# A change to a kernel

A Trainium2 kernel in raw Bass. Each change is traced through the code before it is run; then its result is given, and at the end why.

## The inputs

From the reference program:

~~~python
D_MODEL = 1024
BATCH = 1
SEQ = 256
DEPTH = 1
RET_WIDTH = D_MODEL
RET_HEADS = 8
RET_HEAD_DIM = RET_WIDTH // RET_HEADS
RET_CHUNK = 128
ROPE_BASE = 10000.0
LRU_WIDTH = D_MODEL
LRU_BLOCKS = 8
LRU_BLOCK_DIM = LRU_WIDTH // LRU_BLOCKS
LRU_C = 8.0
CONV_WIDTH = 4
MIX_WIDTH = RET_WIDTH + LRU_WIDTH
IN_SPLITS = (RET_WIDTH, 2 * RET_WIDTH, 3 * RET_WIDTH, 4 * RET_WIDTH, 4 * RET_WIDTH + LRU_WIDTH)
IN_WIDTH = 4 * RET_WIDTH + 2 * LRU_WIDTH
NORM_EPS = 1e-6
DEPTH_2 = 2
CTX_LEN = 256
GRID_W = 64
N_BRANCH = 3
BRANCH_W = D_MODEL // 2
HEAD_DIM = 64
ML_HEADS = 4
ML_HEAD_DIM = BRANCH_W // ML_HEADS
ML_CHUNK = 64
GQA_HEADS = BRANCH_W // HEAD_DIM
GQA_KV_HEADS = 2
GQA_GROUP = GQA_HEADS // GQA_KV_HEADS
NA_HEADS = BRANCH_W // HEAD_DIM
NA_WIN_R = 8
NA_WIN_C = 16
Q_BLOCK = 128
ROPE_THETA = 10000.0
FFN_DIM = ((8 * D_MODEL // 3 + 127) // 128) * 128
CONV_K = 3
EPS = 1e-6
IN_SPLITS_2 = tuple(sum(IN_SIZES[:i + 1]) for i in range(len(IN_SIZES) - 1))
def setup_inputs(seed=0):
    out = dict(first_inputs(seed))
    for name, value in second_inputs(seed + 1).items():
        if name != "x":
            out[name + "_2"] = value
    return out
def setup_inputs(seed=0):
    import zlib
    import numpy as np
    out = dict(_drawn_inputs(seed))
    spreads = {}
    factors = {'conv_b': 2.829,
     'gate_a_b': 34.225,
     'gate_x_b': 23.445,
     'g_post_ffn_2': 2.762,
     'g_ml_out_2': 3.097,
     'g_q_2': 8.0,
     'g_k_2': 8.0,
     'na_rpb_2': 25.557,
     'conv_b_2': 5.458}
    for name, (base, spread) in spreads.items():
        noise = np.random.default_rng([zlib.crc32(name.encode()), seed]).standard_normal(out[name].shape)
        drawn = base * np.exp(spread * noise) if base else spread * noise
        out[name] = jnp.asarray(drawn.astype(out[name].dtype))
    for name, factor in factors.items():
        out[name] = (out[name] * factor).astype(out[name].dtype)
    return out
~~~

## The kernel

This version passes the check below. Parts that the changes do not touch are left out, as marked.

~~~python
from contextlib import ExitStack
import numpy as np
import concourse.bass as bass
from concourse import mybir
F32 = mybir.dt.float32
F32R = mybir.dt.float32r
ACT = mybir.ActivationFunctionType
ALU = mybir.AluOpType
AX = mybir.AxisListType
P = 128
D = 1024
KD = D // P
T = 256
NT = T // P
TT = 2 * T
COLS = 512
KP = 2
RING = 4
# ... lines 19 to 25 left out
AH = 8
HD = 64
BW = 512
FF = 2816
FB = FF // P
GRID = 64
# ... lines 32 to 63 left out
def chunk(name, l, first, end, tiles=KD):
    return [(name, l, c, k) for c in range(first, end) for k in range(0, tiles, KP)]
def stream():
    out = chunk("w_in", 0, 0, 12)
    for first, end in ((KD, 2 * KD), (0, KD // 2), (KD // 2, KD)):
        for c in range(2):
            out += [("w_out", 0, c, k) for k in range(first, end, KP)]
    for l in range(LAYERS):
        out += chunk("w_in_2", l, 0, 9)
        for b in range(3):
            for half in range(2):
                out += chunk("w_in_2", l, 9 + 2 * b + half, 10 + 2 * b + half)
                out += chunk("w_branch", l, 2 * b + half, 2 * b + half + 1, BW // P)
        out += chunk("w_out_2", l, 0, 2)
# ... lines 78 to 83 stand in the diff
FIRST_DOWN = stream().index(("w_down", 0, 0, 0))
FIRST_UP = stream().index(("w_up", 0, 0, 0))
def mod_after():
    at = [3, 3, 8, 10, 12, 15, 20, 21, 23, 26, 28, 36, 37, 41, 42, 46]
    for half in range(6):
        first = FIRST_MERGE + 6 * half
        at += [first + 4 + i for i in range(4)] if half < 4 else [first + 3 + i // 2 for i in range(8)]
    for c in range(FB // 2):
        at += [FIRST_UP + 4 * c + 5 + i for i in range(2 if c < 8 else 4)]
    at += [FIRST_DOWN + 4 + 4 * k // 5 for k in range(20)]
    return at
def build(nc, wst, mods_in, c_in, x_in, ctx_in, vec_in, tab_in, rot_in, decay_in, gatew_in, rowg_in, gout_in, bias_in, out, plan,
          planning):
    es = ExitStack()
# ... lines 98 to 104 left out
    w_raw = sb("w_raw", [P, RING, KP * COLS], 48 * KB)
    w_hi = sb("w_hi", [P, RING, KP, COLS], 64 * KB, F32R)
    w_lo = sb("w_lo", [P, RING, KP, COLS], 80 * KB, F32R)
# ... lines 108 to 131 left out
    S = R
# ... lines 133 to 135 left out
    aq = sb("aq", [P, 2 * NT, BW], S)
# ... lines 137 to 195 left out
    raw_loaded = [es.enter_context(nc.semaphore(f"raw_loaded{s}")) for s in range(RING)]
# ... lines 197 to 214 left out
    class Counter:
        def __init__(self, name):
            self.name, self.sem, self.n = name, es.enter_context(nc.semaphore(name)), 0
        def next(self, key):
            self.n += 1
            plan[(self.name, key)] = (self.name, self.n)
            return self.sem, 1
        def at(self, key):
            assert planning or (self.name, key) in plan, (self.name, key)
            name, n = plan.get((self.name, key), (self.name, 1))
# ... lines 225 to 305 left out
    def take(pe, key, pool="rot"):
# ... lines 307 to 311 left out
        plan[("bank", key)] = b, uses[b]
        return bank[b]
    def filled(key):
        b = plan[("bank", key)][0]
        fills[b] += 1
        plan[("filled", key)] = ("bank", b, fills[b], pieces[0])
        return bank_filled[b], 1
    def psum(key):
        return bank[plan.get(("bank", key), (0, 1))[0]]
    def filled_at(key):
        kind, b, n, _ = plan.get(("filled", key), ("bank", 0, 1, 0))
        return bank_filled[b] if kind == "bank" else piece_used, n
    def drained_at(key):
        b, n = plan.get(("bank", key), (0, 1))
# ... lines 326 to 339 left out
    class Steps:
# ... lines 341 to 349 left out
        def drain(self, key):
            b, n = plan.get(("bank", key), (0, 1))
# ... lines 352 to 355 left out
        def mark(self, counter, key):
            plan[(counter.name, key)] = self.at
    A, W = Steps("act_chain"), Steps("dve_chain")
    with nc.Block() as block:
        @block.sync
        def _(sp):
            sp.dma_start(tab[:], tab_in).then_inc(tab_loaded, 16)
            sp.dma_start(vec[:], vec_in).then_inc(vec_loaded, 16)
            after = mod_after()
            m = 0
            for p in range(NPIECES):
                s = p % RING
                if p >= RING:
                    sp.wait_ge(lo0_ready, p - RING + 1)
                    sp.wait_ge(lo1_ready, p - RING + 1)
                sp.dma_start(w_raw[:, s, :], wst[p]).then_inc(raw_loaded[s], 16)
                if p == RING - 1:
                    sp.dma_start(rot[:], rot_in).then_inc(rot_loaded, 16)
                    sp.dma_start(c_rows[:], c_in).then_inc(c_loaded, 16)
                if p == 2 * RING - 1:
                    sp.dma_start(gatew[:], gatew_in).then_inc(gatew_loaded, 16)
                if p == 4 * RING - 1:
                    sp.dma_start(decay[:], decay_in).then_inc(decay_loaded, 16)
                    sp.dma_start(rowg[:], rowg_in).then_inc(rowg_loaded, 16)
                while m < len(after) and after[m] <= p:
# ... lines 381 to 385 left out
        def _(pool):
            def split_lo(i, s, first):
                pool.wait_ge(hi_ready, i * RING + s + 1)
                if not first:
                    pool.wait_ge(piece_used, (i - 1) * RING + s + 1)
                nc.gpsimd.tensor_tensor(w_lo[:, s, 0, :], w_raw[:, s, 0:COLS], w_hi[:, s, 0, :].bitcast(F32),
                                        ALU.subtract).then_inc(lo0_ready, 1)
            for s in range(RING):
                split_lo(0, s, True)
            with pool.Fori(1, NPIECES // RING) as i:
                for s in range(RING):
                    split_lo(i, s, False)
        @block.tensor
        def _(pe):
            def gemm(banks, tiles, x_hi, x_lo, weights_stationary, beside=None, inputs=None,
# ... lines 401 to 405 left out
                order = [([p], banks) for p in range(n - RING if by_bank else n)]
                if by_bank:
                    order += [(range(n - RING, n), [bank_]) for bank_ in banks]
                for some, of in order:
                    for p in some:
                        s = (at + p) % RING
                        pieces[0] = at + p + 1
                        if of[0][0] == banks[0][0]:
# ... lines 414 to 418 left out
                        for key, subs in of:
# ... lines 420 to 430 left out
                            if key == banks[-1][0]:
                                mm.then_inc(piece_used, 1)
                                if p == n - 1 and closes:
                                    plan[("filled", key)] = ("piece", 0, at + n, at + n)
                            elif p == n - 1 and closes:
                                mm.then_inc(*filled(key))
                                b, count = plan[("filled", key)][1:3]
                                plan[("filled", key)] = ("bank", b, count, at + n - RING + 1 if by_bank else at + n)
# ... lines 439 to 445 left out
            def gemm_T(key, xs, x_hi, x_lo, n=4, tiles=KD, **more):
                gemm(blocks_T(key, n, None, xs), tiles, x_hi, x_lo, True, **more)
            def gemm_tok(key, tts, x_hi, x_lo, tiles=KD, cols=COLS, at=0, **more):
                per = 512 // cols
                banks = []
                for g in range(len(tts) // per):
                    banks.append(((key, g), [(slice(j * cols, (j + 1) * cols), slice(at, at + cols),
                                              slice(tts[g * per + j] * P, (tts[g * per + j] + 1) * P)) for j in range(per)]))
                gemm(banks, tiles, x_hi, x_lo, False, **more)
# ... lines 455 to 457 left out
            for g in range(KD // 2):
# ... lines 459 to 463 left out
                mm.then_inc(*filled(("xT", g)))
            xs = slice(0, T)
            def gate(n):
# ... lines 467 to 471 left out
                mm.then_inc(*filled(("gate", n)))
            def ret_scores(h):
# ... lines 474 to 478 left out
                mm.then_inc(*filled(("rs", h)))
            def ret_out(h):
# ... lines 481 to 486 left out
                mm.then_inc(*filled(("ro", h)))
            def ret_turn(h):
# ... lines 489 to 492 left out
                mm.then_inc(*filled(("ry", h)))
# ... lines 494 to 523 left out
            def out_last():
                at = pieces[0]
                for t in range(NT):
                    for c in range(2):
                        key = (("out", c), t)
                        for p in range(2):
# ... lines 530 to 536 left out
                            for kk in range(KP):
                                k = 4 + KP * p + kk
                                for i, (w, x) in enumerate(((w_hi, mix_hi), (w_hi, mix_lo), (w_lo, mix_hi))):
                                    mm = pe.matmul(psum(key)[:], x[:, k, t * P:(t + 1) * P], w[:, n % RING, kk, :],
# ... lines 541 to 543 left out
                        if t == NT - 1:
                            plan[("filled", key)] = ("piece", 0, at + 2 * (c + 1), at + 2 * (c + 1))
                        else:
                            mm.then_inc(*filled(key))
                            b, count = plan[("filled", key)][1:3]
                            plan[("filled", key)] = ("bank", b, count, at + 1)
# ... lines 550 to 572 left out
            def norm_T(l, which, tts):
                for t in tts:
                    pe.wait_ge(*xn_ready.at((l, which, t)))
                for k in range(KD):
# ... lines 577 to 579 left out
                    mm.then_inc(*filled(("nT", l, which, k)))
            def normed(l, which):
                return lambda p: hT_ready.at((l, which, KP * p + KP - 1))
            def spread(l, which, sets):
                pe.wait_ge(*gcol_ready.at((l, which)))
                for s in sets:
                    for half in range(2):
                        ps = take(pe, ("spread", l, which, s, half), "acc")
                        for j in range(4):
                            k = half * 4 + j
                            mm = pe.matmul(ps[:, j * P:(j + 1) * P], gcol[:, k, 1 - s:2 - s].to_broadcast([P, P]),
                                           ident, start=True, stop=True)
                        mm.then_inc(*filled(("spread", l, which, s, half)))
            for l in range(LAYERS):
# ... lines 594 to 599 left out
                norm_T(l, "mix", tts)
                def turn_heads():
                    for t in q_tts:
                        pe.wait_ge(*aq_ready.at((l, t)))
                    for j in range(4):
                        ps = take(pe, ("gqT", l, j))
                        for t in q_tts:
                            mm = pe.transpose(ps[:, t * P:(t + 1) * P], aq[:, t, j * P:(j + 1) * P], ident)
                        mm.then_inc(*filled(("gqT", l, j)))
                    for t in tts:
                        pe.wait_ge(*ak_ready.at((l, t)))
                    for j in range(2):
# ... lines 612 to 614 left out
                        mm.then_inc(*filled(("gkT", l, j)))
                def attention(kind, q_, k_, v_, prob):
                    pe.wait_ge(*drained_at((("nv", l), 3) if kind == "na" else ("gkT", l, 1)))
                    units = [(h, t) for h in range(AH) for t in q_tts]
                    def keys(t):
                        return TT if t >= 2 else T
                    def a_scores(u):
# ... lines 622 to 627 left out
                        mm.then_inc(*filled((kind, "s", l, h, t)))
                    def a_turn(u):
# ... lines 630 to 634 left out
                        mm.then_inc(*filled((kind, "t", l, h, t)))
                    def a_out(u):
# ... lines 637 to 647 left out
                        if h % 2 == 1 and t == q_tts[-1]:
                            mm.then_inc(*filled((kind, "o", l, h // 2)))
# ... lines 650 to 660 left out
                banks = [((("kv", l), g), [(slice(j * T, (j + 1) * T), slice(0, T),
                                           slice((2 * g + j) * P, (2 * g + j + 1) * P)) for j in range(2)])
                         for g in range(2)]
                outs = [(key, take(pe, key), subs, False) for key, subs in banks]
                gkey = ("gates", l)
                outs.append((gkey, take(pe, gkey), [(every, slice(T, T + P), every)], True))
                for p in range(KD // KP):
                    s = pieces[0] % RING
# ... lines 669 to 672 left out
                    pe.wait_ge(*normed(l, "mix")(p))
                    for key, ps, subs, stationary in outs:
# ... lines 675 to 682 left out
                        if p == KD // KP - 1 and key != gkey:
                            mm.then_inc(*filled(key))
                    mm.then_inc(piece_used, 1)
                    if p == KD // KP - 1:
                        plan[("filled", gkey)] = ("piece", 0, pieces[0], pieces[0])
                gemm_tok(("aq", l), q_tts, hT_hi, hT_lo)
# ... lines 689 to 706 left out
                mm.then_inc(*filled(("acol", l)))
                pe.wait_ge(*drained_at((("mv", l), 3)))
                pe.wait_ge(*drained_at(("acol", l)))
                def ml_rows(h):
                    for d in range(2):
# ... lines 712 to 716 left out
                        mm.then_inc(*filled(("mb", l, h, d)))
                def ml_scores(h, s):
# ... lines 719 to 721 left out
                    mm.then_inc(*filled(("ms", l, h, s)))
                def ml_out(h, d):
                    pe.wait_ge(*ml_w_ready.at((l, h)))
                    for g in range(len(q_tts) // 2):
# ... lines 726 to 732 left out
                        mm.then_inc(*filled(("mh", l, h, d, g)))
# ... lines 734 to 750 left out
                def merge(b, beside=None):
                    for half in range(2):
                        gemm_T(("zg", l, b, half), qs, hT_hi, hT_lo, beside=beside)
                        if half == 0:
# ... lines 755 to 757 left out
                        gemm_T(("br", l, b, half), qs, yT_hi, yT_lo, tiles=BW // P, beside=beside)
                def turn_mlstm():
                    pe.wait_ge(*ml_y.at(l))
                    for h in range(MH):
# ... lines 762 to 764 left out
                        mm.then_inc(*filled(("my", l, h)))
# ... lines 766 to 770 left out
                for c in range(2):
                    gemm_tok(("wo", l, c), q_tts, hT_hi, hT_lo, by_bank=c == 1,
                             inputs=None if c else lambda p, l=l: merged_ready.at((l, KP * p + KP - 1)))
                    if c == 0:
                        spread(l, "mix", sets)
# ... lines 776 to 785 left out
        def _(act):
            a = nc.scalar
            def split_hi(upto):
                while hi_done[0] < min(upto, NPIECES):
                    p = hi_done[0]
                    act.wait_ge(raw_loaded[p % RING], 16 * (p // RING + 1))
                    if p >= RING:
                        act.wait_ge(piece_used, p - RING + 1)
                    a.activation(w_hi[:, p % RING].rearrange("p k n -> p (k n)"), w_raw[:, p % RING, :],
                                 ACT.Copy).then_inc(hi_ready, 1)
                    hi_done[0] += 1
            def ahead(key):
                split_hi(plan.get(("filled", key), (0, 0, 0, 0))[3] + RING - 1)
# ... lines 799 to 818 left out
            split_hi(RING)
# ... lines 820 to 848 left out
            def tok(c, dst, func):
                half = slice(0, COLS) if c < 6 else slice(COLS, D)
                for g in range(2):
# ... lines 852 to 854 left out
                    a.activation(dst[:, g, half], psum(key)[:], func).then_inc(*A.drain(key))
# ... lines 856 to 912 left out
            for t in range(NT):
                a.activation(v1[:, t, :], resid[0][:, t, :], ACT.Square, accum_out=ss[:, 56 + t:57 + t]).then_inc(*A.next())
                act.wait_ge(*A.last())
                a.activation(rs[:, 56 + t:57 + t], ss[:, 56 + t:57 + t], ACT.Sqrt, scale=1.0 / D, bias=eps[:])\
                    .then_inc(*A.tell(root_ready, (0, "mix", t)))
# ... lines 918 to 936 left out
            def output(l, which, w, tts, o, junk, gains, nxt):
                for c in range(2):
                    for g, t in enumerate(tts):
# ... lines 940 to 942 left out
                        if c == 0:
                            if which == "mix" and g == 0:
# ... lines 945 to 958 left out
                    if c == 0:
                        if which == "ffn":
                            act.wait_ge(*fT_ready.at((l, FB // 2 - 1)))
                        for s in sorted({t // 2 for t in tts}):
                            for half in range(2):
                                key = ("spread", l, which, s, half)
                                ahead(key)
                                act.wait_ge(*filled_at(key))
                                a.activation(gains[:, s, half * COLS:(half + 1) * COLS], psum(key)[:], ACT.Copy)\
                                    .then_inc(*A.drain(key))
                        A.mark(gain_ready, (l, which))
            for l in range(LAYERS):
# ... lines 971 to 976 left out
                if l == 0:
                    for t in range(2, 4):
                        norm_root(0, "mix", t)
                norm(l, "mix", tts)
# ... lines 981 to 997 left out
                def evac_tok(key, ts, out_of, func=ACT.Copy, beside=None):
                    def evacuate(g, key):
                        dst, src = out_of(ts[g], psum(key))
                        a.activation(dst, src, func).then_inc(*A.drain(key))
                    slots([(key, g) for g in range(len(ts))], evacuate, beside=beside)
                def attention(kind, q_, prob):
                    units = [(h, t) for h in range(AH) for t in q_tts]
# ... lines 1005 to 1071 left out
                for g, t in enumerate(q_tts):
                    key = (("aq", l), g)
                    ahead(key)
                    act.wait_ge(*filled_at(key))
                    a.activation(aq[:, t, :], psum(key)[:], ACT.Copy).then_inc(*A.drain(key))
# ... lines 1077 to 1130 left out
                def merge(b, beside=None):
                    per = 512 // nq
                    for half in range(2):
                        def gate(g, key):
                            if half:
# ... lines 1136 to 1141 left out
                        slots([(("zg", l, b, half), g) for g in range(4 // per)], gate, beside=beside)
# ... lines 1143 to 1145 left out
                        if half == 1 and b < 2:
# ... lines 1147 to 1162 left out
                output(l, "mix", "wo", q_tts, o_mix, junk_mix, gain_mix, (l, "ffn"))
# ... lines 1164 to 1184 left out
                        act.wait_ge(*ffn_prod.at((l, done)))
                        a.activation(fT_hi[:, 2 * done:2 * done + 2, t0:TT], conv[:, 0:2, conv_cols(done)], ACT.Copy)\
                            .then_inc(*A.tell(fT_hi_ready, (l, done)))
                output(l, "ffn", "down", q_tts, o_ffn, junk_ffn, gain_ffn, None if last else (l + 1, "mix"))
            act.wait_ge(out_stored, 32)
        @block.vector
        def _(dve):
            v = nc.vector
            lo_done = [0]
            def split_lo(upto):
                while lo_done[0] < min(upto, NPIECES):
                    p = lo_done[0]
                    dve.wait_ge(hi_ready, p + 1)
# ... lines 1198 to 1205 stand in the diff
            dve.wait_ge(*root_ready.at("b1"))
            v.reciprocal(rs[:, 2:4], rs[:, 0:2]).then_inc(*W.next())
            dve.wait_ge(*W.last())
            for t in range(NT):
                v.tensor_scalar(xn1[:, t, :], resid[1][:, t, :], rs[:, 2 + t:3 + t], None, ALU.mult)\
                    .then_inc(*W.tell(xn_ready, ("b1", t)))
            for g in range(KD // 2):
# ... lines 1213 to 1218 stand in the diff
            v.tensor_tensor(lam[:, 2, :], lam[:, 2, :], lam[:, 3, :], ALU.add).then_inc(*W.next())
            dve.wait_ge(*W.last())
            v.tensor_scalar(lam[:, 0, :], lam[:, 2, :], -8.0, None, ALU.mult).then_inc(*W.next())
            v.tensor_scalar(lam[:, 1, :], lam[:, 2, :], -16.0, None, ALU.mult).then_inc(*W.tell(lam_scaled, 0))
            after = mod_after()
            def modulations():
# ... lines 1225 to 1231 stand in the diff
                    for s in range(sets):
                        w = mod_w[:, m % MOD_SLOTS, :]
                        product = w if s == sets - 1 else junk_rows[:] if m in range(16, 48) else probT[:].rearrange("p a t -> p (a t)")
                        mm = v.scalar_tensor_tensor(product, w, 1.0, c_rows[:, s, :], ALU.mult, ALU.mult,
                                                    accum_out=modT[:, l, j, s:s + 1])
                        mm.then_inc(*(W.next() if s < sets - 1 else (mod_used, 1)))
                        yield
            mods = modulations()
            def mod_ops(n):
                for _ in range(n):
                    next(mods, None)
            def mod_bias(l, j0, j1, sets, done):
                dve.wait_ge(mod_used, done)
                b = V(f"b_mod{l}", j0, j1 - j0).unsqueeze(2).to_broadcast([P, j1 - j0, sets])
                v.tensor_tensor(modT[:, l, j0:j1, 0:sets], modT[:, l, j0:j1, 0:sets], b, ALU.add).then_inc(*W.next())
            def rotate(key, dst, b, rotated, tk):
# ... lines 1248 to 1251 left out
                for half in (slice(0, HD), slice(HD, P)):
                    src = slice(HD, P) if half.start == 0 else slice(0, HD)
                    v.tensor_tensor(rot_tmp[half, :, :], ps[src, :, :], rot[src, 1, :].unsqueeze(1).to_broadcast([HD, 2, T]), ALU.mult)\
# ... lines 1255 to 1314 left out
                    .then_inc(*W.drain(("ry", h)))
            def rotated(c, dst, ready, i):
                for g in range(2):
                    rotate((("in", c), g), dst, 2 * (i + g), ready, i + g)
            def lru_input(n):
                ahead(("gate", n))
                dve.wait_ge(*drained_at(("gate", n)))
                v.tensor_tensor(lru_i[:, n, :], lru_i[:, n, :], xc[:, n, :], ALU.mult).then_inc(*W.tell(lru_ix, n))
            def lru_gating(n):
                ahead((("in", 6 + n // 4), n % 4 // 2))
                dve.wait_ge(*drained_at((("in", 6 + n // 4), n % 4 // 2)))
                v.tensor_tensor(xc[:, n, :], xc[:, n, :], glT[:, n, :], ALU.mult).then_inc(*W.tell(lru_gated, n))
            def lru_lo(n):
# ... lines 1328 to 1358 stand in the diff
            mod_ops(2)
            ret_decay(1)
            ret_norm(0)
            for g in range(2):
                ahead((("in", 5), g))
                dve.wait_ge(*drained_at((("in", 5), g)))
            ret_gate(0)
            ret_decay(2)
            ret_norm(1)
            ret_gate(1)
            ret_lo(0)
            ret_decay(3)
            ret_norm(2)
            ret_gate(2)
            ret_lo(1)
            for n in range(4):
                lru_gating(n)
            ret_norm(3)
            ret_gate(3)
            ret_lo(2)
            for n in range(4):
                lru_lo(n)
            ret_lo(3)
            for n in range(4, HEADS):
# ... lines 1383 to 1392 stand in the diff
            ret_decay(5)
            ret_norm(4)
            ret_decay(6)
            ret_norm(5)
            for g in range(2):
                ahead((("in", 11), g))
                dve.wait_ge(*drained_at((("in", 11), g)))
            ret_gate(4)
            ret_gate(5)
            ret_decay(7)
            ret_norm(6)
            ret_gate(6)
            ret_lo(4)
# ... lines 1406 to 1410 left out
            mod_ops(2)
            mod_bias(0, 0, 16, 2, 16)
            for t in range(NT):
# ... lines 1414 to 1425 left out
                v.scalar_tensor_tensor(resid[1][:, t, :], resid[1][:, t, :], rs[:, 2 + t:3 + t], gout_row[:],
                                       ALU.mult, ALU.mult).then_inc(*W.tell(resid_ready, (0, "mix", 2 + t)))
            def norm_gains(l, which):
                o = 0 if which == "mix" else 3
                pre = V(f"g_pre_{which}{l}", 0, KD)
                dve.wait_ge(*W.last())
                n = 2 if l == 0 or which == "mix" else 1
# ... lines 1433 to 1436 left out
            def post_gains(l, which):
                o = 0 if which == "mix" else 3
# ... lines 1439 to 1449 left out
            def norm(l, which, tts):
                o = 0 if which == "mix" else 3
# ... lines 1452 to 1462 left out
                            .then_inc(*(W.drain(key) if n == len(parts) - 1 else W.next()))
                    W.mark(hT_tmp_ready, (l, which, k))
                    if k:
                        norm_lo(l, which, k - 1, t0)
                norm_lo(l, which, KD - 1, t0)
            def norm_lo(l, which, k, t0):
                dve.wait_ge(*hT_hi_ready.at((l, which, k)))
                v.tensor_tensor(hT_lo[:, k, t0:TT], ptmp[:, k % 4, t0:TT], hT_hi[:, k, t0:TT].bitcast(F32), ALU.subtract)\
                    .then_inc(*W.tell(hT_ready, (l, which, k)))
            def post(l, which, w, tts, o, gains, nxt):
                ahead(("spread", l, which, tts[-1] // 2, 1))
                dve.wait_ge(*gain_ready.at((l, which)))
                if nxt is not None:
# ... lines 1476 to 1482 stand in the diff
                    mod_ops(10)
                    mod_bias(1, 24, MOD_BLOCKS, 1, 96)
                for g, t in enumerate(tts):
                    key = ((w, l, 1), g)
                    ahead(key)
                    dve.wait_ge(*stat_ready.at((l, which, t)))
                    v.tensor_tensor(ss[:, 24 + t:25 + t], ss[:, 8 + 2 * t:9 + 2 * t], ss[:, 9 + 2 * t:10 + 2 * t], ALU.add)\
                        .then_inc(*W.tell(post_ms, (l, which, t)))
                    v.tensor_tensor(o[:, t, COLS:D], psum(key)[:], gains[:, t // 2, COLS:D], ALU.mult).then_inc(*W.drain(key))
                    dve.wait_ge(*W.last())
                    dve.wait_ge(*post_root.at((l, which, t)))
                    v.reciprocal(ss[:, 28 + t:29 + t], rs[:, 4 + t:5 + t]).then_inc(*W.next())
                    dve.wait_ge(*W.last())
                    r = resid[t // 2][:, t % 2, :]
                    v.scalar_tensor_tensor(r, o[:, t, :], ss[:, 28 + t:29 + t], r, ALU.mult, ALU.add)\
                        .then_inc(*W.tell(resid_ready, (*(nxt or ("end",)), t)))
                    if nxt is not None:
                        norm_tile(*nxt, t)
            for l in range(LAYERS):
# ... lines 1502 to 1509 left out
                if l == 0:
                    norm_gains(0, "mix")
                    for t in tts:
                        norm_tile(0, "mix", t)
                norm(l, "mix", tts)
# ... lines 1515 to 1517 left out
                for g, t in enumerate(q_tts):
                    ahead((("aq", l), g))
                    dve.wait_ge(*drained_at((("aq", l), g)))
                    dve.wait_ge(*W.last())
                    v.tensor_tensor(sq, aq[:, t, :], aq[:, t, :], ALU.mult).then_inc(*W.next())
                    dve.wait_ge(*W.last())
                    v.tensor_reduce(ss[:, 8 + 8 * t:16 + 8 * t], sq.rearrange("p (h d) -> p h d", h=AH), AX.X, ALU.add)\
                        .then_inc(*W.next())
                sq = gprob[:, 1, :]
                dve.wait_ge(*ak_raw.at((l, 1)))
                v.tensor_tensor(sq, ak[:].rearrange("p t c -> p (t c)"), ak[:].rearrange("p t c -> p (t c)"), ALU.mult)\
                    .then_inc(*W.next())
                dve.wait_ge(*W.last())
                v.tensor_reduce(ss[:, 40:48], sq.rearrange("p (h d) -> p h d", h=AH), AX.X, ALU.add).then_inc(*W.next())
                dve.wait_ge(*W.last())
                v.tensor_scalar(ss[:, 8:48], ss[:, 8:48], 1.0 / HD, EPS, ALU.mult, ALU.add).then_inc(*W.tell(qk_ss, l))
                dve.wait_ge(*qk_root.at(l))
                v.reciprocal(ss[:, 8:48], rs[:, 8:48]).then_inc(*W.next())
                dve.wait_ge(*W.last())
# ... lines 1537 to 1552 stand in the diff
                        q5 = a_[:, t, :].rearrange("p (h a b i) -> p h a b i", h=n, a=2, b=2)
                        t5 = gprob[:, t - 2, 0:n * HD].rearrange("p (h a b i) -> p h a b i", h=n, a=2, b=2)
                        s5 = s_.rearrange("p (a b i) -> p a b i", a=2, b=2)
                        for b in range(2):
# ... lines 1557 to 1568 stand in the diff
                    s = h % 4
                    dve.wait_ge(bias_loaded[s], 16 * (2 * l + h // 4 + 1))
                    b_ = nbias[:, s, :, :]
                    v.tensor_tensor(b_, b_, tab[:, TAT["window"]:TAT["window"] + GRID].unsqueeze(1).to_broadcast([P, 6, GRID]),
                                    ALU.add).then_inc(*W.next())
                def attention(kind, prob):
                    units = [(h, t) for h in range(AH) for t in q_tts]
                    n_ = len(units)
                    if kind == "na":
                        for h in range(AH // 2):
                            load_bias(h)
                        dve.wait_ge(*W.last())
                    def maxes(u):
                        h, t = units[u]
# ... lines 1583 to 1595 left out
                            dve.wait_ge(*W.last())
                        v.tensor_reduce(att[:, u % 4, 0:1], ps[:, 0:nk], AX.X, ALU.max, negate=True)\
                            .then_inc(*W.tell(neg_max, (kind, l, h, t)))
                    def normalise(u):
                        h, t = units[u]
                        nk = TT if t >= 2 else T
                        dve.wait_ge(*exp_done.at((kind, l, h, t)))
                        v.reciprocal(att[:, u % 4, 3:4], att[:, u % 4, 1:2]).then_inc(*W.next())
                        dve.wait_ge(*W.last())
                        v.tensor_scalar(prob[:, u % 4, 0:nk], prob[:, u % 4, 0:nk], att[:, u % 4, 3:4], None, ALU.mult)\
                            .then_inc(*W.tell(prob_ready, (kind, l, h, t)))
                    for u in range(n_ + 3):
                        if u < n_:
                            maxes(u)
# ... lines 1610 to 1616 stand in the diff
                kd = kdup[:].rearrange("p t (h r d) -> p (t h) r d", h=2, r=2)
                src = ak[:].rearrange("p t (h d) -> p (t h) d", h=2)
                v.tensor_copy(kd[:, :, 0, :], src).then_inc(*W.next())
                v.tensor_copy(kd[:, :, 1, :], src).then_inc(*W.next())
                for t in tts:
                    W.mark(ak_ready, (l, t))
                def zeros(p, n):
                    return zero[p, 0:1].to_broadcast([MH, n])
                def gate_rows():
                    dve.wait_ge(*log_ready.at(l))
                    fwd, bwd = slice(0, MH), slice(32, 32 + MH)
                    v.scalar_tensor_tensor(rows[0:G, 2, :], rows[0:G, 1, :], 0.0, rows[0:G, 2, :], ALU.min, ALU.subtract)\
                        .then_inc(*W.next())
                    v.memset(rows[0:G, 3, :], 0.0).then_inc(*W.next())
# ... lines 1631 to 1742 left out
                                ml_exponents(h, d, s)
                    if h:
                        ml_norm(h - 1, 1)
                    if h < MH:
                        ml_weights(h)
                dve.wait_ge(*zo_ready.at(l))
                if last:
                    v.memset(ss[:, 8:16], 1.0).then_inc(*W.next())
                for t in q_tts:
                    for h in range(MH):
                        y = ptmp[:, t, h * P:(h + 1) * P]
                        v.tensor_tensor(ml_w[:, 0, 0, h * P:(h + 1) * P], y, y, ALU.mult).then_inc(*W.next())
                    dve.wait_ge(*W.last())
# ... lines 1756 to 1761 stand in the diff
                dve.wait_ge(*W.last())
                for t in q_tts:
                    for h in range(MH):
# ... lines 1765 to 1770 stand in the diff
                    ahead(key)
                    dve.wait_ge(*yT_hi_ready.at((l, 0, h)))
                    v.scalar_tensor_tensor(yT_lo[:, h, t0:TT], psum(key)[:, t0:TT], V(f"g_ml{l}", h),
                                           yT_hi[:, h, t0:TT].bitcast(F32), ALU.mult, ALU.subtract).then_inc(*W.drain(key))
                W.mark(yT_ready, (l, 0))
                def merge(b, beside=None):
                    per = 512 // nq
                    banks = 4 // per
                    for half in range(2):
                        for n in range(KD // KP * banks):
                            if beside:
# ... lines 1782 to 1787 stand in the diff
                                    branch(b, half, g, per)
                                if beside:
                                    beside.slot()
                        if b == 2:
                            W.mark(merged_sum, (l, half))
                    if b < 2:
                        if b == 1:
                            beside.finish()
                        ahead((("br", l, b, 1), banks - 1))
                        for j in range(4):
                            dve.wait_ge(*yT_hi_ready.at((l, b + 1, j)))
                            v.tensor_tensor(yT_lo[:, j, t0:TT], (gqT, nqT)[b][:, j, t0:TT], yT_hi[:, j, t0:TT].bitcast(F32),
                                            ALU.subtract).then_inc(*W.next())
                        W.mark(yT_ready, (l, b + 1))
                def branch(b, half, g, per):
                    key = (("br", l, b, half), g)
                    ahead(key)
                    dve.wait_ge(*filled_at(key))
                    ahead((("zg", l, b, half), g))
                    dve.wait_ge(*drained_at((("zg", l, b, half), g)))
                    gate = ptmp[:, g * per:(g + 1) * per, t0:TT]
                    ps = psum(key)[:].rearrange("p (b t) -> p b t", b=per)
                    m = merged[:, 4 * half + g * per:4 * half + (g + 1) * per, t0:TT]
                    if b == 0:
                        v.tensor_tensor(m, ps, gate, ALU.mult).then_inc(*W.drain(key))
                        W.mark(gate_used, (l, b, half, g))
                    else:
                        v.tensor_tensor(gate, ps, gate, ALU.mult).then_inc(*W.drain(key))
                        dve.wait_ge(*W.last())
                        v.tensor_tensor(m, m, gate, ALU.add).then_inc(*W.tell(gate_used, (l, b, half, g)))
# ... lines 1818 to 1826 left out
                if l == 0:
                    mod_bias(0, 16, 48, 2, 48)
                    post_gains(0, "mix")
                post(l, "mix", "wo", q_tts, o_mix, gain_mix, (l, "ffn"))
                norm(l, "ffn", q_tts)
                per = 512 // nq
                for c in range(FB // 2 + lag):
                    for g in range(4 // per if c < FB // 2 else 0):
                        key = (("up", l, c), g)
                        ahead(key)
                        if not last:
                            mod_ops(1)
# ... lines 1839 to 1844 left out
                                blk = 2 * c + q % 2 + (FB if q >= 2 else 0)
                                ps = psum(key)[:, j * nq:(j + 1) * nq].rearrange("p (s t) -> p s t", t=T)
                                cv = conv[:, q, conv_cols(c)].rearrange("p (s t) -> p s t", t=T)
                                src, dst = (ps[:, :, 0:T - 1], cv[:, :, 1:T]) if tap == 0 else (ps[:, :, 1:T], cv[:, :, 0:T - 1])
                                v.scalar_tensor_tensor(dst, src, V(f"ffn_w{l}", tap * 2 * FB + blk), dst, ALU.mult, ALU.add)\
                                    .then_inc(*(W.drain(key) if tap == 2 and j == per - 1 else W.next()))
                            W.mark(conv_done, (l, c))
                    done = c - lag
                    if done >= 0:
                        dve.wait_ge(*ffn_silu.at((l, done)))
                        a_ = conv[:, 0:2, conv_cols(done)]
                        v.tensor_tensor(a_, a_, conv[:, 2:4, conv_cols(done)], ALU.mult).then_inc(*W.tell(ffn_prod, (l, done)))
                        dve.wait_ge(*fT_hi_ready.at((l, done)))
                        v.tensor_tensor(fT_lo[:, 2 * done:2 * done + 2, t0:TT], a_,
                                        fT_hi[:, 2 * done:2 * done + 2, t0:TT].bitcast(F32), ALU.subtract)\
                            .then_inc(*W.tell(fT_ready, (l, done)))
                if not last:
                    mod_ops(10)
                    mod_bias(1, 0, BOTH_MODS, 2, 64)
                    mod_bias(1, BOTH_MODS, 24, 1, 72)
                post(l, "ffn", "down", q_tts, o_ffn, gain_ffn, None if last else (l + 1, "mix"))
    es.close()
def pieces_of(w, cols):
    w = np.asarray(w)
    cols = np.asarray(cols)
    block = np.where(cols >= 0, w[:, np.maximum(cols, 0)], np.zeros((), w.dtype))
    return block.reshape(-1, KP, P, COLS).transpose(0, 2, 1, 3).reshape(-1, P, KP * COLS)
def chunk_columns(name, c):
    r = np.arange
    if name == "w_in":
        first = [8, 9, 0, 2, 4, 6, 10, 11, 1, 3, 5, 7][c]
        return r(first * COLS, (first + 1) * COLS)
    if name == "w_in_2":
        mq, mk, mv, mo, mg = 0, BW, 2 * BW, 3 * BW, 4 * BW
        aq = mg + 16
        ak, av = aq + BW, aq + BW + P
# ... lines 1881 to 1887 left out
        if c < 9:
            first = [None, aq, mq, mk, mv, mo, nq, nq + BW, nq + 2 * BW][c]
# ... lines 1890 to 1895 left out
def weight_stream(x):
    chunks, out = {}, []
    for name, l, c, k in stream():
# ... lines 1899 to 1930 left out
def shape_tables():
# ... lines 1932 to 1936 left out
    col = i % GRID
    c0 = np.clip(col - WIN // 2, 0, GRID - WIN)
    k = np.arange(GRID)[None, :]
    t[:, TAT["window"]:TAT["window"] + GRID] = np.where((k >= c0[:, None]) & (k < c0[:, None] + WIN), 0, NEG)
    half = HD // 2
    inv = (10000.0 ** (-np.arange(0, half, 2) / half)).astype(np.float32)
# ... lines 1943 to 1966 left out
def kernel(**inputs):
# ... lines 1968 to 1988 left out
    def emit(plan, planning):
# ... lines 1990 to 1994 left out
        build(nc, order["weights"], order["mod_weights"], order["conditions"], order["x"], order["ctx"], order["vectors"], order["tables"], order["rotary"],
              order["decay"], order["gate_weights"], order["head_gains"], order["norm_out_rows"], order["window_bias"],
              out, plan, planning)
        return nc
    plan = {}
    emit(plan, True)
    nc = emit(plan, False)
# ... lines 2002 to 2004 left out
~~~

## The check

Each version is built for the chip and then run in the instruction-level simulator with its race detector on. The run must end, and the outputs must be finite and agree with the reference within bounds. A version can fail by a data race, a semaphore race, a deadlock, NaN or inf, wrong values, a read of memory that it has not written, or a refusal by the build. The simulator fills memory that was never written with NaN and refuses most reads of bytes that still belong to an earlier tile.

## Change 1, to the kernel above

~~~diff
--- before.py
+++ after.py
@@ -78,6 +78,8 @@
         out += chunk("w_up", l, 0, FB // 2)
         out += chunk("w_down", l, 0, 2, FB)
     return out
+def piece(name, l, c):
+    return stream().index((name, l, c, 0))
 NPIECES = len(stream())
 FIRST_MERGE = stream().index(("w_in_2", 0, 9, 0))
 LAST_OUT = stream().index(("w_out", 0, 0, KD // 2))
@@ -1198,8 +1200,8 @@
                     v.tensor_tensor(w_lo[:, p % RING, 1, :], w_raw[:, p % RING, COLS:KP * COLS],
                                     w_hi[:, p % RING, 1, :].bitcast(F32), ALU.subtract).then_inc(lo1_ready, 1)
                     lo_done[0] += 1
-            def ahead(key):
-                split_lo(plan.get(("filled", key), (0, 0, 0, 0))[3] + RING - 1)
+            def ahead(key, more=0):
+                split_lo(plan.get(("filled", key), (0, 0, 0, 0))[3] + RING - 1 + more)
             v.memset(zero[:], 0.0).then_inc(*W.next())
             v.memset(eps[:], EPS).then_inc(*W.tell(eps_ready, 0))
             v.memset(xlT[:, :, 0:3], 0.0).then_inc(*W.next())
@@ -1213,6 +1215,7 @@
                 dve.wait_ge(*xT_hi_ready.at(g))
                 v.tensor_tensor(xT_lo[:, 2 * g:2 * g + 2, :], xt_tmp[:, 2 * g:2 * g + 2, :],
                                 xT_hi[:, 2 * g:2 * g + 2, :].bitcast(F32), ALU.subtract).then_inc(*W.tell(xT_ready, g))
+            split_lo(RING)
             dve.wait_ge(*lam_ready.at(0))
             v.tensor_scalar(lam[:, 3, :], V("lambda", 0, HEADS), -1.0, 0.0, ALU.mult, ALU.max).then_inc(*W.next())
             dve.wait_ge(*W.last())
@@ -1225,7 +1228,7 @@
                 for m in range(LAYERS * MOD_BLOCKS):
                     l, j = divmod(m, MOD_BLOCKS)
                     sets = 2 if l == 0 or j < BOTH_MODS else 1
-                    split_lo(after[m] - 1)
+                    split_lo(after[m])
                     dve.wait_ge(mod_loaded[m % MOD_SLOTS], 16 * (m // MOD_SLOTS + 1))
                     if m:
                         dve.wait_ge(mod_used, m)
@@ -1328,31 +1331,48 @@
                 dve.wait_ge(*lru_hi.at(n))
                 v.tensor_tensor(mix_lo[:, HEADS + n, :], xc[:, n, :], mix_hi[:, HEADS + n, :].bitcast(F32), ALU.subtract)\
                     .then_inc(*W.tell(lru_y, n))
+            split_lo(RING + 1)
             dve.wait_ge(*c_ready.at(0))
-            mod_ops(4)
+            mod_ops(2)
+            split_lo(6)
+            mod_ops(2)
             for n in range(4):
                 conv_block(n)
+                if n:
+                    split_lo(7 + n)
             mod_ops(2)
             for n in range(4, HEADS):
                 conv_block(n)
+                if n > 4:
+                    split_lo(7 + n)
             mod_ops(2)
             rotated(2, qT, q_ready, 0)
+            split_lo(16)
             for n in range(4):
                 lru_input(n)
-            mod_ops(4)
+            mod_ops(2)
+            split_lo(17)
+            mod_ops(2)
             rotated(3, kT, k_ready, 0)
+            split_lo(20)
             for n in range(4, HEADS):
                 lru_input(n)
             mod_ops(2)
+            split_lo(21)
             dve.wait_ge(*lru_e2.at(HEADS - 1))
             v.tensor_scalar(xc[:], xc[:], 1.0, -1.0, ALU.min, ALU.mult).then_inc(*W.tell(lru_clamped, 0))
+            split_lo(22)
             mod_ops(2)
+            split_lo(23)
             dve.wait_ge(*lru_a.at(HEADS - 1))
             dve.wait_ge(*lru_mult.at(0))
             v.tensor_tensor(lru_i[:], lru_i[:], xc[:], ALU.mult).then_inc(*W.next())
             dve.wait_ge(*W.last())
+            split_lo(24)
             for n in range(HEADS):
                 v.tensor_tensor_scan(xc[:, n, :], lru_r[:, n, :], lru_i[:, n, :], 0.0, ALU.mult, ALU.add).then_inc(*W.next())
+                if n == 3:
+                    split_lo(25)
             dve.wait_ge(*W.last())
             dve.wait_ge(decay_loaded, 16)
             ret_decay(0)
@@ -1383,10 +1403,17 @@
                 lru_gating(n)
             for n in range(4, HEADS):
                 lru_lo(n)
-            mod_ops(4)
+            split_lo(36)
+            mod_ops(2)
+            split_lo(37)
+            mod_ops(2)
             rotated(8, qT, q_ready, 2)
-            mod_ops(4)
+            split_lo(40)
+            mod_ops(2)
+            split_lo(41)
+            mod_ops(2)
             rotated(9, kT, k_ready, 2)
+            split_lo(44)
             mod_ops(2)
             ret_decay(4)
             mod_ops(2)
@@ -1476,7 +1503,7 @@
                     norm_gains(*nxt)
                     post_gains(*nxt)
                 for g, t in enumerate(tts):
-                    ahead(((w, l, 0), g))
+                    ahead(((w, l, 0), g), g > 0)
                     dve.wait_ge(*drained_at(((w, l, 0), g)))
                     v.tensor_tensor(o[:, t, 0:COLS], o[:, t, 0:COLS], gains[:, t // 2, 0:COLS], ALU.mult).then_inc(*W.next())
                 if l == 0 and which == "ffn":
@@ -1537,16 +1564,18 @@
                 v.tensor_scalar(ss[:, 8:40], ss[:, 8:40], float(HD) ** -0.5, None, ALU.mult).then_inc(*W.next())
                 dve.wait_ge(*W.last())
                 dve.wait_ge(rowg_loaded, 16)
-                def heads(a_, n, ts, col, which):
+                def heads(a_, n, ts, col, which, upto=0):
                     t1 = ts[-1] + 1
                     heads_of = a_[:, ts[0]:t1, :].rearrange("p t (h d) -> p (t h) d", h=n)
                     m = n * len(ts)
                     v.tensor_tensor(heads_of, heads_of,
                                     ss[:, col + n * ts[0]:col + n * t1].unsqueeze(2).to_broadcast([P, m, HD]), ALU.mult)\
                         .then_inc(*W.next())
+                    split_lo(upto + 0)
                     dve.wait_ge(*W.last())
                     v.tensor_tensor(heads_of, heads_of, rowg[:, l, which, :].unsqueeze(1).to_broadcast([P, m, HD]), ALU.mult)\
                         .then_inc(*W.next())
+                    split_lo(upto + 1)
                     dve.wait_ge(*W.last())
                     for t in (2, 3):
                         s_ = tab[:, TAT["rope_sin"] + (t - 2) * HD:TAT["rope_sin"] + (t - 1) * HD]
@@ -1557,12 +1586,15 @@
                             v.tensor_tensor(t5[:, :, :, b, :], q5[:, :, :, 1 - b, :],
                                             s5[:, :, b, :].unsqueeze(1).to_broadcast([P, n, 2, 16]), ALU.mult)\
                                 .then_inc(*W.next())
+                    split_lo(upto + 2)
                     dve.wait_ge(*W.last())
                     image = a_[:, 2:4, :].rearrange("p t (h d) -> p t h d", h=n)
                     cos = tab[:, TAT["rope_cos"]:TAT["rope_cos"] + 2 * HD].rearrange("p (t d) -> p t d", t=2)
                     v.tensor_tensor(image, image, cos.unsqueeze(2).to_broadcast([P, 2, n, HD]), ALU.mult).then_inc(*W.next())
+                    split_lo(upto + 3)
                     dve.wait_ge(*W.last())
                     v.tensor_tensor(a_[:, 2:4, :], a_[:, 2:4, :], gprob[:, 0:2, 0:n * HD], ALU.add).then_inc(*W.next())
+                    split_lo(upto + 3)
                     dve.wait_ge(*W.last())
                 dve.wait_ge(tab_loaded, 16)
                 def load_bias(h):
@@ -1610,7 +1642,7 @@
                         if 1 <= u <= n_:
                             normalise(u - 1)
                         yield
-                heads(aq, AH, q_tts, 8, 0)
+                heads(aq, AH, q_tts, 8, 0, piece("w_in_2", l, 3))
                 for t in q_tts:
                     W.mark(aq_ready, (l, t))
                 heads(ak, 2, tts, 40, 1)
@@ -1756,6 +1788,7 @@
                     v.tensor_reduce(ss[:, 8 + 4 * t:12 + 4 * t], ml_w[:, 0, 0, :].rearrange("p (h e) -> p h e", h=MH),
                                     AX.X, ALU.add).then_inc(*W.next())
                     dve.wait_ge(*W.last())
+                split_lo(piece("w_in_2", l, 9) + RING - 1)
                 v.tensor_scalar(ss[:, 8:24], ss[:, 8:24], 1.0 / P, EPS, ALU.mult, ALU.add).then_inc(*W.tell(ml_ss, l))
                 dve.wait_ge(*ml_root.at(l))
                 v.reciprocal(ss[:, 8:24], rs[:, 8:24]).then_inc(*W.next())
@@ -1765,6 +1798,7 @@
                         y = ptmp[:, t, h * P:(h + 1) * P]
                         v.scalar_tensor_tensor(y, y, ss[:, 8 + 4 * t + h:9 + 4 * t + h], zo[:, t, h * P:(h + 1) * P],
                                                ALU.mult, ALU.mult).then_inc(*W.next())
+                    split_lo(piece("w_in_2", l, 9) + RING + t - q_tts[0])
                 W.mark(ml_y, l)
                 for h in range(MH):
                     key = ("my", l, h)
@@ -1782,6 +1816,8 @@
                                 beside.slot()
                             if l == 0 and (b == 2 or n % 2):
                                 mod_ops(1)
+                            if n % banks == banks - 1:
+                                split_lo(piece("w_in_2", l, 9 + 2 * b + half) + n // banks + 2)
                         for p in range(BW // P // KP):
                             for g in range(banks):
                                 if p == BW // P // KP - 1:
~~~

### Trace

1. Hunks in order.
 - `piece(name, l, c)`: host index helper.
 - `ahead(key, more=0)` on DVE: adds to the `split_lo` bound. This touches `w_raw`, `w_hi`, `w_lo[:, p % RING, 1, :]`, `hi_ready`, `lo1_ready`.
 - `split_lo(RING)` after the `xT_lo` loop.
 - `split_lo(after[m])` in place of `after[m] - 1`.
 - `split_lo` bounds 5 to 25 among conv, rotate, lru and scan; `mod_ops(4)` cut in two.
 - Bounds 36, 37, 40, 41, 44 later.
 - `post`: one more piece for g > 0.
 - `heads`: argument `upto`, five splits; only `aq` passes a nonzero value.
 - Splits before `ml_ss` and after each t of the `ml_y` products.
 - A split per `banks` slots in `merge`.

2. What one split needs. DVE runs `dve.wait_ge(hi_ready, p + 1)`, then the subtract with `lo1_ready` +1. ACT gives `hi_ready` for p only after `raw_loaded` and `piece_used >= p - RING + 1`, that is, after PE used piece p-4. `lo_done` makes each piece split once and in order, so the increments of `lo1_ready` keep their sequence and number. The operands are the same as before: fp32 inputs and the float32r `w_lo` in SBUF on DVE. Could an early split overwrite `w_lo` while PE reads it? `hi_ready` p+1 carries the wait on `piece_used`, so the slot is free. No new race arises; the danger is a cycle of waits.

3. Do splits between an op and `dve.wait_ge(*W.last())` disturb the chain? They increment only `lo1_ready`. The later wait still names the last chain count, so same-engine dependencies stay guarded, as the Trainium skill on VectorE demands for a read after a write.

4. `piece` returns `stream().index((name, l, c, 0))`. `chunk("w_in_2", l, 0, 9)` and the calls for 9 to 14 all contain k=0, so 3 and 9+2b+half exist. `split_lo` caps at NPIECES.

5. The start. `split_lo(RING)` needs hi 0..3, from ACT's `split_hi(RING)`, with no `piece_used` wait. `xT` is already told by then, so PE can use piece 0. Bounds 5 and 6 need pieces 0 and 1 used and hi 4 and 5. ACT's bound at chunk 0 is 4+3=7, so it covers both. The lines ordering ACT between these are left out.

6. Pace of the modulations. The `yield` stands inside `for s in range(sets)`, so `mod_ops(2)` is one m in layer 0. Sequence: m0 (3), split 6, m1 (3), conv 0..3 with 8, 9, 10, m2 (8), conv 4..7 with 12, 13, 14, m3 (10), rotate, 16, m4 (12), 17, m5 (15), rotate, 20, m6 (20), 21, 22, m7 (21), 23, 24, 25. A DMA for m is issued after piece `after[m]`, which needs pieces up to `after[m]-4` split. The bound `after[m]` covers that.

7. Can ACT supply those? Its bound at chunk c is 4c+7: 11, 15, 19, 23, 27. Bounds 8 to 10 fit chunk 1, 12 to 14 chunk 2, 16 and 17 chunk 3, 20 to 23 chunk 4, 24 and 25 chunk 5. Piece 7 needs piece 3 used, piece 13 needs piece 9, and piece 24 needs piece 20. The clamp is issued before split 22, so ACT's path to `lru_mult` is not held by it. Split 21 does precede the clamp: it needs piece 16 used and hi 20. The old code asked for bound 19 (m6) there. Whether ACT reaches chunk 4 before waiting for `lru_clamped` is in omitted lines; this remains possible but unproven.

8. Later part: m8 (23), 36, m9 (26), 37, m10 (28), rotate 8 (own bound 39), 40, m11 (36), 41, m12 (37), rotate 9 (43), 44, m13 (41), m14 (42), m15 (46). The old code stood at 35 (chunk 7), 39 (rotate 8) and 43 (rotate 9) there, so the new bounds run one or two pieces ahead of the old at the same places. Piece 43 needs piece 39 used, in chunk 9, which rotate 9 has already consumed.

9. `post`, w="wo", first piece X. c=0 is filled at X+4, so g=0 gives X+7 and g>0 gives X+8, piece X+7. That needs piece X+3 used, true once c=0 is filled. ACT's c=1 bound with `by_bank` is X+8+(-RING+1)+3 = X+8, covering it. DVE already waited for `gain_ready`, marked after ACT's c=0 part. For "down" with first piece Y, the bound is Y+15; piece Y+14 needs Y+10 used, the last of c=0. ACT's c=1 bound is Y+22. This closes.

10. `heads(aq)`, B the layer's first piece: `upto` = B+12, bounds up to B+15, so piece B+14 needs B+10 used, in chunk 2. `aq_ready` is marked later. PE waits for it in `turn_heads`, whose call is left out. ACT's bound at the aq keys is B+11 and at chunk 2 is B+15, exactly enough. ACT's `qk_root` work depends on `qk_ss`, told before `heads`. `heads(ak)` has upto 0, so its bounds are 0 to 3, no action.

11. The riskiest place: before `W.mark(ml_y, l)` layer 0 now splits to Z+7 (t=3), Z the first piece of chunk 9. Piece Z+6 needs Z+2 used. If PE ran `turn_mlstm` before the gemm of chunk 9, it would wait for `ml_y` and DVE for PE: a cycle. PE's `merge` runs `gemm_T(("zg", l, b, half), ...)` first and has an omitted `if half == 0:` block before `br`. That block is the natural place for the turn, and `turn_mlstm` being a function suggests a call from elsewhere. Then "my" is filled with pieces[0]=Z+4 and `ahead` for "my" asks Z+7, the very bound added. The call itself is not printed, so this closes by likelihood only.

12. ACT at that place: its `gate` writes the `ptmp` region that holds y, so it should turn "my" out first, with bound Z+7 taken before it waits. That supplies hi Z+6 if the zg gemm is ahead. Layer 1 has two t, bound Z+5, piece Z+4, Z used. The first split, Z+3, needs only Z-2 used.

13. `merge`: layer 0 has banks=4, so n=3, 7, 11, 15 give Z+2..Z+5. The modulations for half < 4 start at n=1, 5, 9, 13 with Z+4..Z+7. At n=13 piece Z+6 needs Z+2 used, finished with PE slot 11. zg has its four banks and needs no branch result of this half. Layer 1, banks=2: n=7 gives Z+5, needing Z used. ACT's zg bound Z+7 covers all; its slot pacing is left out.

14. Weighing. No race, illegal operand or unwritten read appears. The arithmetic is unchanged, and each piece is still split once. The only real threat is a wait cycle. The riskiest access is split Z+7 ahead of `ml_y`, closed by zg preceding `br` in PE's `merge` and by the match with the "my" bound; second is split 21 before the clamp. The bounds everywhere match ACT's own, so the forecast is a pass, with deadlock as the residual.

Verdict before the run: it passes the check (chance of passing: 80 in 100).

### Result

The version deadlocked.

~~~text
DeadlockException: Deadlock detected!
simulate(): machine quiescent with 8 timeline(s) still parked — deadlock:
  Core 0: ACT waits for DVE, DVE waits for ACT.
  The program has branches, so an instruction said to be still to come may never run.
  Core 0: ACT is stuck at I-14128 (Activation, kernel.py:1185): bank_drained0 (Sem108) is 38 and must be >= 39. DVE I-17890 (TensorScalarPtr, kernel.py:1885) would add 1, but comes 4 instructions after I-17883, where DVE is stuck; 22 more instructions would add to it.
  Core 0: DVE is stuck at I-17883 (TensorTensor, kernel.py:1200): hi_ready (Sem120) is 183 and must be >= 184. ACT I-14133 (Activation, kernel.py:796) would add 1, but comes 3 instructions after I-14128, where ACT is stuck; 172 more instructions would add to it.
  Core 0: PE is stuck at I-7430 (EventSemaphore, just before kernel.py:430): hi_ready (Sem120) is 183 and must be >= 184. ACT I-14133 (Activation, kernel.py:796) would add 1, but comes 3 instructions after I-14128, where ACT is stuck; 172 more instructions would add to it.
  Core 0: SP is stuck at I-828 (DMACopy, kernel.py:385): mod_used (Sem142) is 67 and must be >= 68. DVE I-17886 (TensorScalarPtr, kernel.py:1238) would add 1, but comes 2 instructions after I-17883, where DVE is stuck; 28 more instructions would add to it.
  Core 0: PL is stuck at I-1434 (RegisterAlu, just before kernel.py:393): hi_ready (Sem120) is 183 and must be >= 184. ACT I-14133 (Activation, kernel.py:796) would add 1, but 
~~~

## Trying a fix

DVE stands in `split_lo` at `hi_ready` 183, needing 184, so at piece 183. `FIRST_UP` is 144. In `mod_after`, chunk c >= 8 of "up" has `FIRST_UP + 4 * c + 5 + i` with i up to 3; m=67 (`mod_used` is 67) gives 184. The change's `split_lo(after[m])` asks for that, while `ahead` for `("up", 0, 8)` ends at 144+36+3 = 183. ACT's bound there is 183 too. ACT is stuck on `bank_drained0` 39, which DVE adds at the tap product four instructions later; ACT's silu likely waits for `conv_done`. The parent's `after[m] - 1` ended exactly at 183. m=71 and m=75 have the same excess in chunks 9 and 10. The repair must cap m=64 to 75 at the chunk's own bound; other modulations keep the new bound.

~~~diff
--- before.py
+++ after.py
@@ -1229,5 +1229,5 @@
                     l, j = divmod(m, MOD_BLOCKS)
                     sets = 2 if l == 0 or j < BOTH_MODS else 1
-                    split_lo(after[m])
+                    split_lo(after[m] - (64 <= m < 76))
                     dve.wait_ge(mod_loaded[m % MOD_SLOTS], 16 * (m // MOD_SLOTS + 1))
                     if m:
~~~

For m=64 to 75 the bound becomes at most `FIRST_UP + 4 * c + 7`, which `ahead` of the same chunk has already reached, so the split there emits nothing that ACT has not promised. m=76 to 95 keep the higher bounds, up to `FIRST_DOWN + 19`, inside ACT's c=1 bound of at least `FIRST_DOWN + 22`. The residual risk is a cycle the first one hid: `post` for "down", or layer 1's `heads` and `merge`, where ACT's pacing is left out. Chance of passing: 82 in 100.

The patched version deadlocked.

~~~text
DeadlockException: Deadlock detected!
simulate(): machine quiescent with 9 timeline(s) still parked — deadlock:
  Core 0: ACT waits for SP, SP waits for DVE, DVE waits for ACT.
  The program has branches, so an instruction said to be still to come may never run.
  Core 0: ACT is stuck at I-14240 (EventSemaphore, just before kernel.py:796): raw_loaded2 (Sem118) is 800 and must be >= 816. SP I-914 (DMACopy, kernel.py:373) would add 16, but comes 2 instructions after I-911, where SP is stuck; 38 more instructions would add to it.
  Core 0: SP is stuck at I-911 (DMACopy, kernel.py:385): mod_used (Sem142) is 86 and must be >= 87. DVE I-18048 (TensorScalarPtr, kernel.py:1238) would add 1, but comes 5 instructions after I-18039, where DVE is stuck; 9 more instructions would add to it.
[cut]
~~~

### A second try, on top of the first

The first fault is gone: `mod_used` now stands at 86. Another, hidden by it, shows. `FIRST_DOWN` is 188. ACT waits for `raw_loaded2` 816, piece 202. SP, before that load, waits for `mod_used` 87: m=88 has `after` 201 and, likely, two slots. So piece 202 needs m=86 consumed. That is the first of `post`'s `mod_ops(10)`, behind the c=0 products. DVE's line is cut, but m=86 comes 5 instructions on, which fits the split of g=1. There `ahead(((w, l, 0), g), g > 0)` asks for 199+3+1 = 203, so piece 202; the parent's 202 stopped at piece 201, which needs only m=85 consumed. The repair must drop the extra piece where modulations follow the products: "ffn" of layer 0. "mix", and layer 1, have none there and keep it.

~~~diff
--- before.py
+++ after.py
@@ -1504,5 +1504,5 @@
                     post_gains(*nxt)
                 for g, t in enumerate(tts):
-                    ahead(((w, l, 0), g), g > 0)
+                    ahead(((w, l, 0), g), g > 0 and (l > 0 or which == "mix"))
                     dve.wait_ge(*drained_at(((w, l, 0), g)))
                     v.tensor_tensor(o[:, t, 0:COLS], o[:, t, 0:COLS], gains[:, t // 2, 0:COLS], ALU.mult).then_inc(*W.next())
~~~

Layer 0's "ffn" products now ask only up to piece 201, so DVE reaches m=86 and SP goes on. For m=86 to 95 `split_lo(after[m])` needs piece `after[m] - 1`; any modulation SP issues before that piece has a lower `after`, hence a lower m, so two slots suffice. Piece 206, the last asked for, needs piece 202 used, which PE can reach. What remains is layer 1, whose `heads`, `turn_mlstm` and `merge` have not run yet. Chance of passing: 80 in 100.

The patched version passed the check.

The run confirms that both wait cycles are gone, layer 1 included; the patched version was not run on a chip. The patch cures them. It gives up one piece of advance: at the last modulation of up chunks 8 to 10, and in layer 0's "ffn" products for g > 0. Each other hunk is not proven alone. The two slots and the silu's wait for `conv_done` are inferred, since the lines that would show them are left out. DVE's place at the split of g = 1 is inferred too, since its message line is cut.

## Why change 1 failed

Two rules from the code decide the case. First, a DVE split ahead of a drain may not pass the bound that ACT has reached before it waits for that drain. In the up loop this is `FIRST_UP + 4 * c + 7`. Before the change, `after[m] - 1` met that bound exactly at i=3.

Second, DVE may not ask for a piece whose load stands in SP's queue behind a modulation that waits for DVE's own later `mod_used`. In layer 0's "ffn" products, the unraised `ahead` stopped one piece short of such a load.

The same semaphore waits would hang a chip too (not run); the Trainium skill on debugging hangs lists unsatisfiable waits as a cause.

The trace in hindsight. Step 6 is true as far as it goes, but it stopped too soon. It closed `split_lo(after[m])` with "The bound `after[m]` covers that", which tests only the DMA of the modulation. Steps 6 to 8 then followed m up to 15, and step 13 the merge. No step visited the up loop, where `mod_ops(1)` stands before the drain, although `modulations()` serves every m. Step 7 had already written ACT's bound as 4c+7; beside the printed `range(2 if c < 8 else 4)` it would have shown the excess.

Step 9 missed the second fault. For "down" it checked that PE had used piece Y+10 and that ACT's bound covered piece Y+14, then wrote "This closes". It did not ask whether SP could load that piece, although the `while m < len(after) and after[m] <= p` loop stands in SP's queue and `mod_ops(10)` follows the products.

Step 14's "The bounds everywhere match ACT's own" was therefore false. The two doubts it ranked, split 21 before the clamp and split Z+7 before `ml_y`, both stand in the patched version and did not deadlock there.

To carry over. When a split-ahead bound is raised, compare it at every call site, including where a shared table changes pattern, with what the producing engine has issued before it waits for work that this engine does after the split. Then check that the load of the last piece asked for does not stand in its queue behind a transfer that waits for this engine's later work.
